# A change to a kernel

A Trainium2 kernel in Tile for eight cores. Each change is traced through the code before it is run; then its result is given, and at the end why.

## The reference

~~~python
import jax, jax.numpy as jnp
from jax import lax
import numpy as np
D_MODEL = 1024
BATCH = 1
SEQ = 2048
DEPTH = 1
GRID_W = 64
Q_BLOCK = 128
ROPE_THETA = 10000.0
EPS = 1e-6
D_MIX = D_MODEL
A_HEAD_DIM = 64
A_WIDTH = D_MIX // 2
A_HEADS = A_WIDTH // A_HEAD_DIM
A_KV_HEADS = 2
B_WIDTH = D_MIX - A_WIDTH
B_V_HEAD_DIM = 128
B_HEADS = B_WIDTH // B_V_HEAD_DIM
B_NOPE_DIM = 64
B_ROPE_DIM = 32
B_QK_DIM = B_NOPE_DIM + B_ROPE_DIM
B_Q_RANK = 384
B_KV_RANK = 256
_SIZES = (
    A_WIDTH,
    A_KV_HEADS * A_HEAD_DIM,
    A_KV_HEADS * A_HEAD_DIM,
    A_WIDTH,
    B_Q_RANK,
    B_KV_RANK,
    B_ROPE_DIM,
    B_WIDTH,
)
N_IN = int(sum(_SIZES))
_SPLITS = tuple(int(v) for v in np.cumsum(_SIZES)[:-1])
kernel_name = "hybrid_gqa_mla_parallel_groups"
def rms_norm(x, g):
    xf = x.astype(jnp.float32)
    y = xf * lax.rsqrt(jnp.mean(xf * xf, axis=-1, keepdims=True) + EPS)
    return (y * g.astype(jnp.float32)).astype(x.dtype)
def axial_rope_tables(seq_len, dim):
    rows = seq_len // GRID_W
    row = jnp.repeat(jnp.arange(rows, dtype=jnp.float32), GRID_W)
    col = jnp.tile(jnp.arange(GRID_W, dtype=jnp.float32), rows)
    half = dim // 2
    inv = 1.0 / (ROPE_THETA ** (jnp.arange(0, half, 2, dtype=jnp.float32) / half))
    ang_r = row[:, None] * inv[None, :]
    ang_c = col[:, None] * inv[None, :]
    return jnp.cos(ang_r), jnp.sin(ang_r), jnp.cos(ang_c), jnp.sin(ang_c)
def _rotate(xh, cos, sin):
    x1, x2 = jnp.split(xh, 2, axis=-1)
    return jnp.concatenate([x1 * cos - x2 * sin, x1 * sin + x2 * cos], axis=-1)
def apply_axial_rope(x, tables):
    cr, sr, cc, sc = tables
    xf = x.astype(jnp.float32)
    xr, xc = jnp.split(xf, 2, axis=-1)
    out = jnp.concatenate([_rotate(xr, cr, sr), _rotate(xc, cc, sc)], axis=-1)
    return out.astype(x.dtype)
def blocked_attention(q, k, v):
    bsz, n_heads, s_len, dk = q.shape
    n_kv = k.shape[1]
    grp = n_heads // n_kv
    dv = v.shape[-1]
    nb = s_len // Q_BLOCK
    scale = 1.0 / float(np.sqrt(dk))
    qb = q.reshape(bsz, n_kv, grp, nb, Q_BLOCK, dk).transpose(3, 0, 1, 2, 4, 5)
    def one_block(qblk):
        s = jnp.einsum('bkgqd,bksd->bkgqs', qblk, k).astype(jnp.float32) * scale
        p = jax.nn.softmax(s, axis=-1).astype(v.dtype)
        return jnp.einsum('bkgqs,bksd->bkgqd', p, v)
    out = lax.map(one_block, qb)
    out = out.transpose(1, 0, 4, 2, 3, 5)
    return out.reshape(bsz, s_len, n_heads * dv)
def setup_float32(seed: int = 0) -> dict:
    key = jax.random.key(0)
    ks = jax.random.split(key, 16)
    f32 = jnp.float32
    def w(k, shape, fan_in):
        return jax.random.normal(k, shape, f32) * (fan_in ** -0.5)
    def gain(k, shape):
        return 1.0 + 0.02 * jax.random.normal(k, shape, f32)
    return {
        "x": jax.random.normal(ks[0], (BATCH, SEQ, D_MODEL), f32),
        "norm_in": gain(ks[1], (DEPTH, D_MODEL)),
        "w_in": w(ks[2], (DEPTH, D_MODEL, N_IN), D_MODEL),
        "a_q_norm": gain(ks[3], (DEPTH, A_HEAD_DIM)),
        "a_k_norm": gain(ks[4], (DEPTH, A_HEAD_DIM)),
        "b_cq_norm": gain(ks[5], (DEPTH, B_Q_RANK)),
        "b_ckv_norm": gain(ks[6], (DEPTH, B_KV_RANK)),
        "w_uq": w(ks[7], (DEPTH, B_Q_RANK, B_HEADS * B_QK_DIM), B_Q_RANK),
        "w_ukv": w(ks[8], (DEPTH, B_KV_RANK, B_HEADS * (B_NOPE_DIM + B_V_HEAD_DIM)), B_KV_RANK),
        "b_q_norm": gain(ks[9], (DEPTH, B_QK_DIM)),
        "b_k_norm": gain(ks[10], (DEPTH, B_QK_DIM)),
        "w_out": w(ks[11], (DEPTH, D_MIX, D_MODEL), D_MIX),
    }
def reference_float32(x, norm_in, w_in, a_q_norm, a_k_norm, b_cq_norm, b_ckv_norm,
              w_uq, w_ukv, b_q_norm, b_k_norm, w_out):
    bsz, s_len, _ = x.shape
    rope_a = axial_rope_tables(s_len, A_HEAD_DIM)
    rope_b = axial_rope_tables(s_len, B_ROPE_DIM)
    h = x
    for l in range(DEPTH):
        xn = rms_norm(h, norm_in[l])
        proj = jnp.einsum('bsd,dn->bsn', xn, w_in[l])
        a_q, a_k, a_v, a_g, b_cq, b_ckv, b_kr, b_g = jnp.split(proj, _SPLITS, axis=-1)
        q = a_q.reshape(bsz, s_len, A_HEADS, A_HEAD_DIM).transpose(0, 2, 1, 3)
        k = a_k.reshape(bsz, s_len, A_KV_HEADS, A_HEAD_DIM).transpose(0, 2, 1, 3)
        v = a_v.reshape(bsz, s_len, A_KV_HEADS, A_HEAD_DIM).transpose(0, 2, 1, 3)
        q = apply_axial_rope(rms_norm(q, a_q_norm[l]), rope_a)
        k = apply_axial_rope(rms_norm(k, a_k_norm[l]), rope_a)
        y_a = blocked_attention(q, k, v)
        c_q = rms_norm(b_cq, b_cq_norm[l])
        c_kv = rms_norm(b_ckv, b_ckv_norm[l])
        qb = jnp.einsum('bsr,rn->bsn', c_q, w_uq[l]).reshape(bsz, s_len, B_HEADS, B_QK_DIM)
        kvb = jnp.einsum('bsr,rn->bsn', c_kv, w_ukv[l]).reshape(
            bsz, s_len, B_HEADS, B_NOPE_DIM + B_V_HEAD_DIM)
        k_nope, vb = jnp.split(kvb, [B_NOPE_DIM], axis=-1)
        k_rope = jnp.broadcast_to(b_kr[:, :, None, :], (bsz, s_len, B_HEADS, B_ROPE_DIM))
        kb = jnp.concatenate([k_nope, k_rope], axis=-1)
        qb = rms_norm(qb, b_q_norm[l]).transpose(0, 2, 1, 3)
        kb = rms_norm(kb, b_k_norm[l]).transpose(0, 2, 1, 3)
        qb = jnp.concatenate([qb[..., :B_NOPE_DIM],
                              apply_axial_rope(qb[..., B_NOPE_DIM:], rope_b)], axis=-1)
        kb = jnp.concatenate([kb[..., :B_NOPE_DIM],
                              apply_axial_rope(kb[..., B_NOPE_DIM:], rope_b)], axis=-1)
        vb = vb.transpose(0, 2, 1, 3)
        y_b = blocked_attention(qb, kb, vb)
        y = jnp.concatenate([y_a * jax.nn.silu(a_g), y_b * jax.nn.silu(b_g)], axis=-1)
        h = h + jnp.einsum('bsm,md->bsd', y, w_out[l])
    return h
_drawn_inputs = setup_float32
def setup_float32(seed=0):
    import zlib
    import numpy as np
    out = dict(_drawn_inputs(seed))
    spreads = {}
    factors = {'norm_in': 8.0,
     'a_q_norm': 8.0,
     'a_k_norm': 8.0,
     'b_cq_norm': 8.0,
     'b_ckv_norm': 8.0,
     'b_q_norm': 8.0,
     'b_k_norm': 8.0}
    for name, (base, spread) in spreads.items():
        noise = np.random.default_rng([zlib.crc32(name.encode()), seed]).standard_normal(out[name].shape)
        drawn = base * np.exp(spread * noise) if base else spread * noise
        out[name] = __import__('jax').numpy.asarray(drawn.astype(out[name].dtype))
    for name, factor in factors.items():
        out[name] = (out[name] * factor).astype(out[name].dtype)
    return out
def setup_inputs():
    return {k: jnp.asarray(v).astype(jnp.bfloat16) for k, v in setup_float32(0).items()}
def reference(**inputs):
    out = reference_float32(**{k: v.astype(jnp.float32) for k, v in inputs.items()})
    return jax.tree.map(lambda v: v.astype(jnp.bfloat16), out)
~~~

## The kernel

This version passes the check below.

~~~python
import numpy as np
import concourse.bass as bass
import concourse.tile as tile
from concourse import mybir
from concourse.libnrt import PhysicalAddress, get_dma_mask_from_physical, logical_to_physical_core_id
F32 = mybir.dt.float32
F16 = mybir.dt.float16
BF16 = mybir.dt.bfloat16
AF = mybir.ActivationFunctionType
ALU = mybir.AluOpType
AX = mybir.AxisListType
S = 2048
D = 1024
EPS = 1e-6
NH = 8
NB = 4
GRID_W = 64
VW = 2 * 65 + 4 * 129
def input_shard_spec():
    return {"x": (None, ("core_a", "core_b", "hbm"), None)}
def _rope_tables():
    def tab(dim):
        half = dim // 2
        inv = 1.0 / (10000.0 ** (np.arange(0, half, 2, dtype=np.float64) / half))
        tok = np.arange(S)
        row = (tok // GRID_W)[:, None] * inv[None, :]
        col = (tok % GRID_W)[:, None] * inv[None, :]
        c = np.concatenate([np.cos(row), np.cos(row), np.cos(col), np.cos(col)], 1)
        s = np.concatenate([-np.sin(row), np.sin(row), -np.sin(col), np.sin(col)], 1)
        return c, s
    ca, sa = tab(64)
    cb, sb = tab(32)
    t = np.concatenate([ca, sa, cb, sb], 1).astype(np.float32)
    return t.reshape(8, 2, 128, 192).transpose(0, 2, 1, 3).copy()
def kernel(tc, ins, outs):
    from contextlib import ExitStack
    with ExitStack() as es:
        _kernel(tc, ins, outs, es)
def _kernel(tc, ins, outs, es):
    nc = tc.nc
    groups = [list(range(8))]
    rope_d = nc.inline_tensor(_rope_tables().reshape(8 * 128, 384), name="rope_tab")
    id_d = nc.inline_tensor(np.eye(128, dtype=np.float16), name="ident16")
    import ml_dtypes
    idb_d = nc.inline_tensor(np.eye(128).astype(ml_dtypes.bfloat16), name="identb16")
    x, w_in, w_uq, w_ukv, w_out, out = ins["x"], ins["w_in"], ins["w_uq"], ins["w_ukv"], ins["w_out"], outs[0]
    cst = es.enter_context(tc.tile_pool(name="cst", bufs=1))
    wk = es.enter_context(tc.tile_pool(name="wk", bufs=2))
    ps = es.enter_context(tc.tile_pool(name="ps", bufs=1, space=bass.MemoryType.PSUM))
    PSB = {"s": 3, "p1": 2, "am": 3}
    def bank(tag, shape=(128, 512), dt=F32):
        tl = ps.tile(list(shape), dt, name="bk_" + tag, tag=tag, bufs=PSB[tag])
        i = min(range(PSB[tag]), key=lambda k: slots[tag][k])
        nm = tl[:].name
        last_use[nm] = slots[tag][i] + 0.06
        slot_of[nm] = (tag, i)
        return tl
    nc.scalar.preload_act_table_set("natural_log_exp_and_others")
    es.enter_context(tc.manual_schedule())
    free = {"pe": 0.0, "act": 0.0, "dve": 0.0, "pool": 0.0, "dma": 1.2}
    writes = {}
    last_use = {}
    stage_end = [0.0]
    def region(ap):
        pitch, n = ap.ap[0]
        off = ap.offset if isinstance(ap.offset, int) else 0
        ext = sum((c - 1) * abs(st) for st, c in ap.ap[1:]) + 1
        p0, f0 = off // pitch, off % pitch
        return p0, p0 + n, f0, f0 + ext
    def ready(ap):
        r, t = region(ap), 0.0
        for q, e in writes.get(ap.name, ()):
            if e > t and r[0] < q[1] and q[0] < r[1] and r[2] < q[3] and q[2] < r[3]:
                t = e
        return t
    def wrote(ap, e):
        w = writes.setdefault(ap.name, [])
        w.append((region(ap), e))
        if len(w) > 96:
            del w[0]
    def cols(ap):
        n = 1
        for d in ap.shape[1:]:
            n *= d
        return n
    class _Q:
        def __init__(self, eng, key):
            self._e, self._k = eng, key
        def __getattr__(self, nm):
            fn = getattr(self._e, nm)
            key = self._k
            def call(*args, **kw):
                aps = [v for v in list(args) + list(kw.values()) if isinstance(v, bass.AP)]
                outs_ = [aps[0]] + [kw[k] for k in ("accum_out",) if k in kw]
                ins_ = [v for v in aps if all(v is not o for o in outs_)]
                n = max(cols(v) for v in aps[:2])
                psum = any(v.name.startswith("bk_") for v in aps)
                wide = psum or any(v.dtype == F32 for v in aps)
                if key == "pe":
                    n = cols(kw["rhs"]) if "rhs" in kw else 128
                    d = n * (0.513e-3 if free["pe"] > 13.0 else 0.7e-3)
                elif key == "act":
                    d = 0.05 + n * 0.836e-3 + (0.093 if "accum_out" in kw else 0.0)
                elif key == "dve":
                    d = 0.068 + n * (1.042e-3 if wide else 0.522e-3)
                else:
                    d = 0.1 + n * (0.85e-3 if nm == "memset" else 2.1e-3)
                t = free[key]
                for v in ins_:
                    t = max(t, ready(v) + 0.06)
                for v in outs_:
                    t = max(t, last_use.get(v.name, 0.0) if key == "pe" else 0.0)
                free[key] = e = t + d
                for v in outs_:
                    wrote(v, e)
                for v in aps:
                    if v.name in slot_of:
                        tag, i = slot_of[v.name]
                        slots[tag][i] = max(slots[tag][i], e)
                stage_end[0] = max(stage_end[0], e)
                return fn(*args, **kw)
            return call
    slots = {k: [0.0] * v for k, v in PSB.items()}
    slot_of = {}
    V_, A_, P_, T_ = _Q(nc.vector, "dve"), _Q(nc.scalar, "act"), _Q(nc.gpsimd, "pool"), _Q(nc.tensor, "pe")
    SY_ = nc.sync
    def dma_in(dst, src, dur, after=-1.0):
        free["dma"] = max(free["dma"], after + 1.4) + dur
        wrote(dst, free["dma"] + 0.95)
        return SY_.dma_start(out=dst, in_=src)
    xb = cst.tile([128, 2, D], BF16, name="xb")
    gi = cst.tile([8, 128], BF16, name="gi")
    gm = cst.tile([5, 128], BF16, name="gm")
    ident = cst.tile([128, 128], F16, name="ident")
    identb = cst.tile([128, 128], BF16, name="identb")
    nc.scalar.dma_start(out=identb[:], in_=idb_d[:, :])
    nc.scalar.dma_start(out=gi[:], in_=ins["norm_in"][0, :].rearrange("(j p) -> j p", p=128))
    for t in range(2):
        dma_in(xb[:, t, :], x[0, t * 128:(t + 1) * 128, :], 0.8)
    nc.scalar.dma_start(out=ident[:], in_=id_d[:, :])
    W = cst.tile([128, 8, 2464], BF16, name="W")
    wv = w_in[0].rearrange("(j p) n -> p j n", p=128)
    def load_w(a, b, after=-1.0):
        for j in range(8):
            wrote(W[:, j, a:b], max(free["dma"], after + 1.4) + (b - a) * 0.0062 + 0.95)
        free["dma"] = max(free["dma"], after + 1.4) + (b - a) * 0.0062
        return nc.sync.dma_start(out=W[:, :, a:b], in_=wv[:, :, a:b])
    pid = nc.gpsimd.partition_id()
    rope = cst.tile([128, 2, 192], F32, name="rope")
    nc.gpsimd.dma_start(out=rope[:].rearrange("p t f -> p (t f)"), in_=rope_d[bass.ds(pid * 128, 128), :])
    nc.gpsimd.dma_start(out=gm[0:2, :], in_=ins["b_ckv_norm"][0, :].rearrange("(j p) -> j p", p=128))
    nc.gpsimd.dma_start(out=gm[2:5, :], in_=ins["b_cq_norm"][0, :].rearrange("(j p) -> j p", p=128))
    grow = cst.tile([1, 128], BF16, name="grow")
    growb = cst.tile([1, 192], BF16, name="growb")
    nc.sync.dma_start(out=grow[:, 64:128], in_=ins["a_k_norm"][:, :])
    nc.sync.dma_start(out=grow[:, 0:64], in_=ins["a_q_norm"][:, :])
    load_w(512, 768)
    load_w(0, 512)
    nc.sync.dma_start(out=growb[:, 96:192], in_=ins["b_k_norm"][:, :])
    nc.sync.dma_start(out=growb[:, 0:96], in_=ins["b_q_norm"][:, :])
    load_w(1664, 1952)
    wukv = cst.tile([128, 2, 768], BF16, name="wukv")
    dma_in(wukv[:], w_ukv[0].rearrange("(j p) n -> p j n", p=128), 1.2)
    wuq = cst.tile([128, 3, 384], BF16, name="wuq")
    wo = cst.tile([128, 8, D], BF16, name="wo")
    KA = cst.tile([128, 8, 2, 256], F16, name="KA")
    KB = cst.tile([128, 8, 4, 256], F16, name="KB")
    VA = cst.tile([128, 8, 2, 130], BF16, name="VA")
    VB = cst.tile([128, 8, 2, 516], BF16, name="VB")
    kaS = cst.tile([64, 2, 256], F16, name="kaS")
    kbS = cst.tile([96, 4, 256], F16, name="kbS")
    vaS = cst.tile([128, 2, 130], BF16, name="vaS")
    vbS = cst.tile([128, 2, 516], BF16, name="vbS")
    QA = cst.tile([128, 8, 256], F16, name="QA")
    QB = cst.tile([128, 4, 256], F16, name="QB")
    SG = cst.tile([128, 2, D], F32, name="SG")
    ZA = [cst.tile([128, 2, 128], F16, name=f"ZA{i}") for i in range(2)]
    ZB = [cst.tile([128, 128], F16, name=f"ZB{i}") for i in range(2)]
    ones1 = cst.tile([1, 128], BF16, name="ones1")
    epsb = cst.tile([128, 1], F32, name="epsb")
    ONES = float(np.array([0x3C003C00], np.uint32).view(np.float32)[0])
    wz = cst.tile([128, 512], BF16, name="wz")
    V_.memset(wz[:].bitcast(F32), 0.0)
    V_.memset(epsb[:], EPS)
    def warm(n, c=512):
        pwz = bank("am")
        for _ in range(n):
            T_.matmul(pwz[:, 0:c], lhsT=wz[:, 0:128], rhs=wz[:, 0:c], start=True, stop=True)
    warm(8)
    V_.memset(KA[64:128].rearrange("p a b c -> p (a b c)").bitcast(F32), ONES)
    V_.memset(ones1[:], 1.0)
    def fill(ap, val):
        P_.memset(ap.bitcast(F32), val)
    cc_cm = tc.collective(replica_groups=groups, shared_outs=[KA[0:64], VA[:], VB[:], KB[0:96]], sems=4)
    cc = cc_cm.__enter__()
    sm = cc.sems
    def bcast(i, dst, src, pat):
        free["dma"] = max(free["dma"], ready(src) + 0.6) + (1.46, 1.48, 5.87, 4.37)[i]
        wrote(dst, free["dma"] + 0.35)
        return cc.remote_dma_broadcast_einops(dst, src, remote_sem=sm[i], repeat="R p f -> S p R f")
    xT = cst.tile([128, 8, 256], F16, name="xT")
    gcol = cst.tile([128, 13], F32, name="gcol")
    gt = cst.tile([128, 320], F32, name="gt")
    pg = bank("s", (128, 8), BF16)
    ssx = cst.tile([128, 2], F32, name="ssx")
    rx = cst.tile([128, 2], F32, name="rx")
    lnx = cst.tile([128, 2], F32, name="lnx")
    rxs = {n: cst.tile([128, 2], F32, name=f"rx{n}") for n in (64, 256, 384)}
    nrx = cst.tile([128, 2], F32, name="nrx")
    pxt = [bank("am", (128, 8, 128), BF16) for t in range(2)]
    T_.transpose(pg[:], gi[:], identb[0:8, 0:8])
    V_.tensor_copy(gcol[:, 0:8], pg[:])
    for t in range(2):
        junk = wk.tile([128, D], BF16, name="junk", tag="junk")
        A_.activation(junk[:], xb[:, t, :], AF.Square, accum_out=ssx[:, t:t + 1])
    for t in range(2):
        pt = pxt[t]
        for j in range(8):
            T_.transpose(pt[:, j, :], xb[:, t, j * 128:(j + 1) * 128], identb[:])
        sl = slice(t * 128, (t + 1) * 128)
        for j0 in (0, 4):
            V_.tensor_tensor(xT[:, j0:j0 + 4, sl], pt[:, j0:j0 + 4, :], gcol[:, j0:j0 + 4].unsqueeze(2).to_broadcast([128, 4, 128]), op=ALU.mult)
    T16 = cst.tile([128, 2, 4, 2, 96], F16, name="T16")
    def mk_tables(idx, goff, n, rdim, coff):
        no = n - rdim
        if no:
            P_.tensor_copy(T16[:, :, idx, 0, 0:no], gt[:, goff:goff + no].unsqueeze(1).to_broadcast([128, 2, no]))
        P_.tensor_tensor(T16[:, :, idx, 0, no:n], rope[:, :, coff:coff + rdim],
                         gt[:, goff + no:goff + n].unsqueeze(1).to_broadcast([128, 2, rdim]), op=ALU.mult)
        c = rdim // 4
        for a in range(2):
            for b in range(2):
                o = (2 * a + b) * c
                so = goff + no + (2 * a + 1 - b) * c
                P_.tensor_tensor(T16[:, :, idx, 1, no + o:no + o + c], rope[:, :, coff + rdim + o:coff + rdim + o + c],
                                 gt[:, so:so + c].unsqueeze(1).to_broadcast([128, 2, c]), op=ALU.mult)
    pg2 = bank("s", (128, 128))
    T_.matmul(pg2[:], lhsT=ones1[:], rhs=grow[:], start=True, stop=True)
    A_.activation(lnx[:], ssx[:], AF.Ln, bias=epsb[:], scale=1.0 / D)
    A_.activation(rx[:], lnx[:], AF.Exp, scale=-0.5)
    A_.copy(gt[:, 64:128], pg2[:, 64:128])
    A_.activation(gt[:, 0:64], pg2[:, 0:64], AF.Copy, scale=0.125)
    mk_tables(1, 64, 64, 64, 0)
    mk_tables(0, 0, 64, 64, 0)
    for n in (64, 256, 384):
        V_.tensor_scalar_mul(rxs[n][:], rx[:], float(1.0 / np.sqrt(n)))
    V_.tensor_scalar_mul(lnx[:], lnx[:], -0.5)
    V_.tensor_scalar_mul(nrx[:], rx[:], -1.0)
    V_.memset(QA[64:128].rearrange("p a b -> p (a b)").bitcast(F32), 0.0)
    for t in range(2):
        V_.memset(vaS[:, t, :].rearrange("p (k c) -> p k c", c=65)[:, :, 64:65], -1.0)
        V_.memset(vbS[:, t, :].rearrange("p (k c) -> p k c", c=129)[:, :, 128:129], -1.0)
    def proj(ap, t, a, b):
        for j in range(8):
            T_.matmul(ap, lhsT=xT[:, j, t * 128:(t + 1) * 128], rhs=W[:, j, a:b], start=(j == 0), stop=(j == 7), skip_group_check=True)
    def proj_g(ap, t, a, b):
        for j in range(8):
            T_.matmul(ap, lhsT=xT[:, j, t * 128:(t + 1) * 128], rhs=W[:, j, a:b], start=(j == 0), stop=(j == 7), skip_group_check=True)
            if j % 2:
                yield "h"
    def rstd(ss, n, tag):
        r = wk.tile([128, n], F32, name="rstd", tag=tag)
        A_.activation(r[:], ss, AF.Ln, bias=epsb[:])
        A_.activation(r[:], r[:], AF.Exp, scale=-0.5)
        return r
    pA = bank("s", (128, 2, 256))
    for t in range(2):
        proj(pA[:, t, :], t, 512, 768)
    pq0 = bank("p1")
    proj(pq0[:], 0, 0, 512)
    pL = [bank("s", (128, 288)) for t in range(2)]
    proj(pL[0][:], 0, 1664, 1952)
    kv4 = pA[:].rearrange("p t (h d) -> p t h d", d=64)
    sqk = wk.tile([128, 2, 2, 64], F32, name="sqk", tag="sqk")
    for t in range(2):
        A_.activation(sqk[:, t], kv4[:, t, 0:2, :], AF.Square, scale=rxs[64][:, t:t + 1])
    ssk = wk.tile([128, 2, 2], F32, name="ssk", tag="ssk")
    V_.tensor_reduce(ssk[:], sqk[:], axis=AX.X, op=ALU.add)
    rk = wk.tile([128, 4], F32, name="rk", tag="rk")
    A_.activation(rk[:], ssk[:].rearrange("p t h -> p (t h)"), AF.Ln, bias=epsb[:])
    for t in range(2):
        A_.activation(rk[:, 2 * t:2 * t + 2], rk[:, 2 * t:2 * t + 2], AF.Exp, scale=-0.5, bias=lnx[:, t:t + 1])
    for t in range(2):
        A_.activation(vaS[:, t, :].rearrange("p (k c) -> p k c", c=65)[:, :, 0:64], kv4[:, t, 2:4, :], AF.Copy, scale=rx[:, t:t + 1])
    kn = wk.tile([128, 2, 2, 64], F16, name="kn", tag="kn")
    V_.tensor_tensor(kn[:], kv4[:, :, 0:2, :], rk[:].rearrange("p (t h) -> p t h", t=2).unsqueeze(3).to_broadcast([128, 2, 2, 64]), op=ALU.mult)
    ko = wk.tile([128, 2, 2, 64], F16, name="ko", tag="ko")
    kt2 = wk.tile([128, 2, 2, 64], F16, name="kt2", tag="kt2")
    V_.tensor_tensor(ko[:], kn[:], T16[:, :, 1, 0, 0:64].unsqueeze(2).to_broadcast([128, 2, 2, 64]), op=ALU.mult)
    for a in range(2):
        for b in range(2):
            o, so = (2 * a + b) * 16, (2 * a + 1 - b) * 16
            V_.tensor_tensor(kt2[:, :, :, o:o + 16], kn[:, :, :, so:so + 16],
                             T16[:, :, 1, 1, o:o + 16].unsqueeze(2).to_broadcast([128, 2, 2, 16]), op=ALU.mult)
    V_.tensor_tensor(ko[:], ko[:], kt2[:], op=ALU.add)
    def norm_rope(src, H, Dh, rdim, idx, t, o, rr, fast=False, sb=False, sqt=None):
        no = Dh - rdim
        sq = wk.tile([128, H, Dh], F32, name="sq", tag="sq")[:] if sqt is None else sqt[:].rearrange("p t h d -> p (t h) d")
        A_.activation(sq, src, AF.Square, scale=rxs[64][:, t:t + 1] if rr else float(Dh ** -0.5))
        yield "h", 1.2
        ss = wk.tile([128, H], F32, name="ss", tag="ss")
        V_.tensor_reduce(ss[:], sq, axis=AX.X, op=ALU.add)
        yield "h", 1.4
        r = wk.tile([128, H], F32, name="rq", tag="rq")
        A_.activation(r[:], ss[:], AF.Ln, bias=epsb[:])
        if rr:
            A_.activation(r[:], r[:], AF.Exp, scale=-0.5, bias=lnx[:, t:t + 1])
        else:
            A_.activation(r[:], r[:], AF.Exp, scale=-0.5)
        yield "h", 1.2
        E_ = V_ if fast else P_
        qn = wk.tile([128, H, Dh], F16, name="qn", tag="qn")
        (P_ if sb else V_).tensor_tensor(qn[:], src, r[:].unsqueeze(2).to_broadcast([128, H, Dh]), op=ALU.mult)
        yield None, (0.3 if sb else 1.0)
        E_.tensor_tensor(o, qn[:], T16[:, t, idx, 0, 0:Dh].unsqueeze(1).to_broadcast([128, H, Dh]), op=ALU.mult)
        t2 = wk.tile([128, H, rdim], F16, name="t2", tag="t2")
        t2v = t2[:].rearrange("p h (a b c) -> p h a b c", a=2, b=2)
        qv = qn[:, :, no:Dh].rearrange("p h (a b c) -> p h a b c", a=2, b=2)
        Ts = T16[:, t, idx, 1, no:Dh].rearrange("p (a b c) -> p a b c", a=2, b=2)
        for b in range(2):
            E_.tensor_tensor(t2v[:, :, :, b, :], qv[:, :, :, 1 - b, :], Ts[:, :, b, :].unsqueeze(1).to_broadcast([128, H, 2, rdim // 4]), op=ALU.mult)
        E_.tensor_tensor(o[:, :, no:Dh], o[:, :, no:Dh], t2[:], op=ALU.add)
        yield None, (1.3 if fast else 3.2)
    def run(g):
        for _ in g:
            pass
    def qa_half(t, g, src, fast=False):
        qo = wk.tile([128, 4, 64], F16, name="qo", tag="qo")
        yield from norm_rope(src.rearrange("p (h d) -> p h d", h=4), 4, 64, 64, 0, t, qo[:], True, fast, not fast)
        pt = bank("am", (64, 4, 128), F16)
        for h in range(4):
            T_.transpose(pt[:, h, :], qo[:, h, :], ident[:])
        A_.copy(QA[0:64, 4 * g:4 * g + 4, t * 128:(t + 1) * 128], pt[:])
        yield None
    q0s = cst.tile([128, 256], F32, name="q0s")
    gq0 = qa_half(0, 0, pq0[:, 0:256], True)
    next(gq0)
    A_.copy(q0s[:], pq0[:, 256:512])
    next(gq0)
    next(gq0)
    ptk = bank("am", (64, 2, 256), F16)
    for t in range(2):
        for h in range(2):
            T_.transpose(ptk[:, h, t * 128:(t + 1) * 128], ko[:, t, h, :], ident[:])
    ka_last = V_.tensor_copy(kaS[:], ptk[:])
    proj(pL[1][:], 1, 1664, 1952)
    warm(1)
    n0 = bcast(0, KA[0:64].rearrange("p r k t -> p r (k t)"), kaS[:].rearrange("p k t -> p (k t)"), None)
    n1 = bcast(1, VA[:].rearrange("p r t f -> p r (t f)"), vaS[:].rearrange("p t f -> p (t f)"), None)
    DEP = mybir.DependencyInfo(mybir.DependencyClass.Sync, mybir.DependencyReason.DATA)
    i1 = load_w(1280, 1664)
    i2 = dma_in(wuq[:], w_uq[0].rearrange("(j p) n -> p j n", p=128), 0.9)
    for ii in (i1, i2):
        tc.add_manual_dep(ii.ins, ka_last.ins.name, DEP, reason="loads behind the exchange")
    for z in ZA:
        fill(z[:].rearrange("p a b -> p (a b)"), 0.0)
    ssc = cst.tile([128, 2], F32, name="ssc")
    kr = cst.tile([128, 2, 32], F32, name="kr")
    sskr = cst.tile([128, 2], F32, name="sskr")
    rc = wk.tile([128, 2], F32, name="rc", tag="rc")
    cn = cst.tile([128, 2, 256], F16, name="cn")
    cT = cst.tile([128, 2, 2, 128], F16, name="cT")
    sq4 = cst.tile([128, 2, 4, 64], F32, name="sq4")
    knr = cst.tile([128, 2, 4, 64], F32, name="knr")
    krr = cst.tile([128, 2, 32], F32, name="krr")
    kr2 = cst.tile([128, 2, 32], F32, name="kr2")
    ss4 = cst.tile([128, 2, 4], F32, name="ss4")
    kb = cst.tile([128, 2, 4, 96], F16, name="kb")
    knn = cst.tile([128, 2, 4, 64], F16, name="knn")
    for t in range(2):
        sqc = wk.tile([128, 256], BF16, name="sqc", tag="junk")
        A_.activation(sqc[:], pL[t][:, 0:256], AF.Square, scale=rxs[256][:, t:t + 1], accum_out=ssc[:, t:t + 1])
    A_.activation(rc[:], ssc[:], AF.Ln, bias=epsb[:])
    for t in range(2):
        A_.activation(rc[:, t:t + 1], rc[:, t:t + 1], AF.Exp, scale=-0.5, bias=lnx[:, t:t + 1])
    pg2b = bank("am", (128, 192))
    pg3 = bank("s", (128, 5), BF16)
    T_.matmul(pg2b[:], lhsT=ones1[:], rhs=growb[:], start=True, stop=True)
    T_.transpose(pg3[:], gm[:], identb[0:5, 0:5])
    run(gq0)
    for t in range(2):
        A_.activation(cn[:, t, :], pL[t][:, 0:256], AF.Copy, scale=rc[:, t:t + 1])
    A_.copy(gcol[:, 8:13], pg3[:])
    A_.activation(gt[:, 128:224], pg2b[:, 0:96], AF.Copy, scale=float(1.0 / np.sqrt(96.0)))
    A_.copy(gt[:, 224:320], pg2b[:, 96:192])
    for t in range(2):
        A_.activation(kr[:, t, :], pL[t][:, 256:288], AF.Copy, scale=rx[:, t:t + 1])
    mk_tables(3, 224, 96, 32, 128)
    def lat():
        yield None, 0.3
        ptc = bank("am", (128, 2, 2, 128), F16)
        for t in range(2):
            for j in range(2):
                T_.transpose(ptc[:, t, j, :], cn[:, t, j * 128:(j + 1) * 128], ident[:])
        for j in range(2):
            A_.activation(cT[:, :, j, :], ptc[:, :, j, :], AF.Copy, scale=gcol[:, 8 + j:9 + j])
        P_.tensor_tensor(krr[:], kr[:], T16[:, :, 3, 0, 64:96], op=ALU.mult)
        for a in range(2):
            for b in range(2):
                o, so = (2 * a + b) * 8, (2 * a + 1 - b) * 8
                P_.tensor_tensor(kr2[:, :, o:o + 8], kr[:, :, so:so + 8], T16[:, :, 3, 1, 64 + o:64 + o + 8], op=ALU.mult)
        P_.tensor_tensor(krr[:], krr[:], kr2[:], op=ALU.add)
        yield None, 1.0
        for t in range(2):
            for i in range(2):
                pu = bank("am", (128, 384))
                for j in range(2):
                    T_.matmul(pu[:], lhsT=cT[:, t, j, :], rhs=wukv[:, j, i * 384:(i + 1) * 384], start=(j == 0), stop=(j == 1))
                puv = pu[:].rearrange("p (h d) -> p h d", h=2)
                A_.activation(sq4[:, t, 2 * i:2 * i + 2, :], puv[:, :, 0:64], AF.Square, scale=float(96.0 ** -0.5))
                A_.copy(vbS[:, t, 258 * i:258 * (i + 1)].rearrange("p (k c) -> p k c", c=129)[:, :, 0:128], puv[:, :, 64:192])
                A_.copy(knr[:, t, 2 * i:2 * i + 2, :], puv[:, :, 0:64])
                yield None, 0
        for t in range(2):
            sq3 = wk.tile([128, 32], F32, name="sq3", tag="sq3")
            A_.activation(sq3[:], kr[:, t, :], AF.Square, scale=float(96.0 ** -0.5), accum_out=sskr[:, t:t + 1])
        n2 = bcast(2, VB[:].rearrange("p r t f -> p r (t f)"), vbS[:].rearrange("p t f -> p (t f)"), None)
        V_.tensor_reduce(ss4[:], sq4[:], axis=AX.X, op=ALU.add)
        V_.tensor_tensor(ss4[:], ss4[:], sskr[:].unsqueeze(2).to_broadcast([128, 2, 4]), op=ALU.add)
        yield None, 1.2
        r4 = rstd(ss4[:].rearrange("p t h -> p (t h)"), 8, "r4")
        r4v = r4[:].rearrange("p (t h) -> p t h", t=2)
        yield None, 0.9
        V_.tensor_tensor(knn[:], knr[:], r4v.unsqueeze(3).to_broadcast([128, 2, 4, 64]), op=ALU.mult)
        P_.tensor_tensor(kb[:, :, :, 64:96], krr[:].unsqueeze(2).to_broadcast([128, 2, 4, 32]), r4v.unsqueeze(3).to_broadcast([128, 2, 4, 32]), op=ALU.mult)
        V_.tensor_tensor(kb[:, :, :, 0:64], knn[:], T16[:, :, 3, 0, 0:64].unsqueeze(2).to_broadcast([128, 2, 4, 64]), op=ALU.mult)
        fill(KB[96:128].rearrange("p a b c -> p (a b c)"), ONES)
        yield None, 1.6
        for t in range(2):
            pt3 = bank("am", (96, 4, 128), F16)
            for h in range(4):
                T_.transpose(pt3[:, h, :], kb[:, t, h, :], ident[:])
            kb_last = A_.copy(kbS[:, :, t * 128:(t + 1) * 128], pt3[:])
            yield None, 0
        n3 = bcast(3, KB[0:96].rearrange("p r k t -> p r (k t)"), kbS[:].rearrange("p k t -> p (k t)"), None)
        i1 = load_w(768, 1280)
        i2 = load_w(1952, 2464)
        i3 = dma_in(wo[:], w_out[0].rearrange("(j p) n -> p j n", p=128), 6.4)
        for ii in (i1, i2, i3):
            tc.add_manual_dep(ii.ins, kb_last.ins.name, DEP, reason="loads behind the exchange")
        cc.wait_inc(sm[2], n2, acquire=[VB[:]])
        cc.wait_inc(sm[3], n3, acquire=[KB[0:96]])
        cc_cm.__exit__(None, None, None)
        yield None
    cc.wait_inc(sm[0], n0, acquire=[KA[0:64]])
    cc.wait_inc(sm[1], n1, acquire=[VA[:]])
    sscq = cst.tile([128, 2], F32, name="sscq")
    def cq_path(t, fast=False):
        pc = bank("am", (128, 384))
        yield from proj_g(pc[:], t, 1280, 1664)
        A_.activation(wk.tile([128, 384], BF16, name="sqcq", tag="junk")[:], pc[:], AF.Square, scale=rxs[384][:, t:t + 1],
                      accum_out=sscq[:, t:t + 1])
        r = wk.tile([128, 1], F32, name="rcq", tag="rcq")
        A_.activation(r[:], sscq[:, t:t + 1], AF.Ln, bias=epsb[:])
        A_.activation(r[:], r[:], AF.Exp, scale=-0.5, bias=lnx[:, t:t + 1])
        cqn = wk.tile([128, 384], F16, name="cqn", tag="cqn")
        A_.activation(cqn[:], pc[:], AF.Copy, scale=r[:, 0:1])
        yield None, 2.2
        pt2 = bank("am", (128, 3, 128), F16)
        for j in range(3):
            T_.transpose(pt2[:, j, :], cqn[:, j * 128:(j + 1) * 128], ident[:])
        cqT = wk.tile([128, 3, 128], F16, name="cqT", tag="cqT")
        for j in range(3):
            A_.activation(cqT[:, j, :], pt2[:, j, :], AF.Copy, scale=gcol[:, 10 + j:11 + j])
        yield "a", 1.1
        pu = bank("am", (128, 384))
        for j in range(3):
            T_.matmul(pu[:], lhsT=cqT[:, j, :], rhs=wuq[:, j, :], start=(j == 0), stop=(j == 2))
        yield "h"
        qo = wk.tile([128, 4, 96], F16, name="qbo", tag="qbo")
        yield from norm_rope(pu[:].rearrange("p (h d) -> p h d", h=4), 4, 96, 32, 2, t, qo[:], False, fast)
        pt = bank("am", (96, 4, 128), F16)
        for h in range(4):
            T_.transpose(pt[:, h, :], qo[:, h, :], ident[:])
        A_.copy(QB[0:96, :, t * 128:(t + 1) * 128], pt[:])
        yield "a"
    def gate(t, i):
        pgt = bank("am")
        yield from proj_g(pgt[:], t, 768 if i == 0 else 1952, 1280 if i == 0 else 2464)
        gs = wk.tile([128, 512], F32, name="gs", tag="gs", bufs=3)
        yield "h", 0.3
        V_.tensor_scalar(gs[:], pgt[:], nrx[:, t:t + 1], 80.0, op0=ALU.mult, op1=ALU.min)
        yield None, 1.8
        e = wk.tile([128, 512], F32, name="ge", tag="ge")
        A_.activation(e[:], gs[:], AF.Exp)
        yield None
        A_.activation(e[:], e[:], AF.Ln, bias=1.0)
        yield None
        A_.activation(e[:], e[:], AF.Exp, scale=-1.0)
        P_.tensor_tensor(SG[:, t, i * 512:(i + 1) * 512], gs[:], e[:], op=ALU.mult)
        yield None
    units = []
    for t in range(2):
        units += [("A", t, g) for g in range(4)] + [("B", t, h) for h in range(4)]
    mx = {}
    def p1_seq():
        for u, (kind, t, g) in enumerate(units):
            for uu, nm in ((2, "q0b"), (4, "kb"), (4, "cq0"), (8, "qa1"), (12, "cq1")):
                if u == uu:
                    need(nm)
            H = 2 if kind == "A" else 1
            mx[u] = wk.tile([128, H, 4], F32, name="mx", tag="mx" + kind)
            for h in range(H):
                for c in range(4):
                    pb = bank("p1" if u or c % 2 else "s")
                    if kind == "A":
                        T_.matmul(pb[:], lhsT=QA[:, 2 * g + h, t * 128:(t + 1) * 128], rhs=KA[:, 2 * c:2 * c + 2, g // 2, :], start=True, stop=True)
                    else:
                        T_.matmul(pb[:], lhsT=QB[:, g, t * 128:(t + 1) * 128], rhs=KB[:, 2 * c:2 * c + 2, g, :], start=True, stop=True)
                    V_.tensor_reduce(mx[u][:, h, c:c + 1], pb[:], axis=AX.X, op=ALU.max)
                    if h == H - 1 and c == 3:
                        z = (ZA if kind == "A" else ZB)[u % 2]
                        if kind == "A":
                            V_.tensor_reduce(z[:, :, 64:65].rearrange("p h o -> p (h o)"), mx[u][:], axis=AX.X, op=ALU.max, negate=True)
                        else:
                            V_.tensor_reduce(z[:, 96:97], mx[u][:, 0, :], axis=AX.X, op=ALU.max, negate=True)
                    yield u
            pend.append([u, free["dve"] + 0.1])
    pend = []
    done = set()
    def p1_fin(u):
        kind, t, g = units[u]
        pm = bank("am")
        z = (ZA if kind == "A" else ZB)[u % 2]
        if kind == "A":
            for h in range(2):
                T_.matmul(pm[:, h * 128:(h + 1) * 128], lhsT=z[:, h, :], rhs=ident[:], start=True, stop=True)
            A_.copy(QA[64:65, 2 * g:2 * g + 2, t * 128:(t + 1) * 128], pm[64:65, 0:256].rearrange("p (h q) -> p h q", h=2))
        else:
            T_.matmul(pm[:, 0:128], lhsT=z[:], rhs=ident[:], start=True, stop=True)
            A_.copy(QB[96:97, g, t * 128:(t + 1) * 128], pm[96:97, 0:128])
        done.add(u)
    gen = p1_seq()
    p1_over = [False]
    pulls = [0]
    ends, tot = [], 0
    for kind, t, g in units:
        tot += 8 if kind == "A" else 4
        ends.append(tot)
    wants = {ends[1]: ("q0b",), ends[3]: ("kb", "cq0"), ends[7]: ("qa1",), ends[11]: ("cq1",)}
    def fin_z(now=False):
        if pend and (now or p1_over[0] or pend[0][1] <= free["pe"]):
            p1_fin(pend.pop(0)[0])
    def pull():
        if not p1_over[0]:
            try:
                next(gen)
                pulls[0] += 1
            except StopIteration:
                p1_over[0] = True
    def p1_stall():
        return min(slots["p1"]) - free["pe"]
    def may_pull(n):
        if p1_over[0]:
            return False
        if pulls[0] in ends and any(e[0] in wants.get(pulls[0], ()) for e in jobs):
            return False
        if pulls[0] > n + 8 + 6:
            return False
        return p1_stall() < 0.1
    def must_pull(n):
        m = min(n + 3, len(steps) - 1)
        return not p1_over[0] and pulls[0] < ends[steps[m][0]]
    def S_(u, j):
        kind, t, g = units[u]
        sp = bank("s")
        P = wk.tile([128, 4, 128], BF16, name="P", tag="P", bufs=4)
        if kind == "A":
            for tt in range(2):
                T_.matmul(sp[:, tt * 256:(tt + 1) * 256], lhsT=KA[:, j, g // 2, tt * 128:(tt + 1) * 128], rhs=QA[:, 2 * g:2 * g + 2, t * 128:(t + 1) * 128], start=True, stop=True)
        else:
            for i in range(4):
                r, tt = (j * 4 + i) // 2, i % 2
                T_.matmul(sp[:, i * 128:(i + 1) * 128], lhsT=KB[:, r, g, tt * 128:(tt + 1) * 128], rhs=QB[:, g, t * 128:(t + 1) * 128], start=True, stop=True)
        A_.activation(P[:].rearrange("p h q -> p (h q)"), sp[:], AF.Exp)
        return P
    accs = {}
    yn = cst.tile([128, D], F32, name="yn")
    y = {}
    def PV(u, j, P):
        kind, t, g = units[u]
        if j == 0:
            accs[u] = bank("am")
        acc = accs[u]
        for i in range(4):
            if kind == "A":
                tt, h = i // 2, i % 2
                T_.matmul(acc[:, h * 65:(h + 1) * 65], lhsT=P[:, i, :], rhs=VA[:, j, tt, (g // 2) * 65:(g // 2 + 1) * 65],
                          start=(j == 0 and i == 0), stop=(j == 7 and tt == 1), skip_group_check=True)
            else:
                kt = j * 4 + i
                T_.matmul(acc[:, 0:129], lhsT=P[:, i, :], rhs=VB[:, kt // 2, kt % 2, g * 129:(g + 1) * 129],
                          start=(kt == 0), stop=(kt == 15), skip_group_check=True)
    def fin_unit(u):
        kind, t, g = units[u]
        acc = accs[u]
        if t:
            need(f"g{t}{0 if kind == 'A' else 1}")
        if t not in y:
            y[t] = cst.tile([128, D], BF16, name=f"y{t}")
        rcp = wk.tile([128, 4], F32, name="rcp", tag="rcp")
        if kind == "A":
            av = acc[:, 0:130].rearrange("p (h c) -> p h c", c=65)
            V_.reciprocal(rcp[:, 0:2], av[:, :, 64])
            o = g * 128
            yt = wk.tile([128, 2, 64], F32, name="yt", tag="yt") if t else yn[:, o:o + 128].rearrange("p (h d) -> p h d", h=2)
            V_.tensor_tensor(yt[:] if t else yt, av[:, :, 0:64], rcp[:, 0:2].unsqueeze(2).to_broadcast([128, 2, 64]), op=ALU.mult)
            if t:
              P_.tensor_tensor(y[t][:, o:o + 128], yt[:].rearrange("p h d -> p (h d)"), SG[:, t, o:o + 128], op=ALU.mult)
        else:
            V_.reciprocal(rcp[:, 0:1], acc[:, 128:129])
            o = 512 + g * 128
            if t == 0:
              V_.tensor_scalar_mul(yn[:, o:o + 128], acc[:, 0:128], rcp[:, 0:1])
            else:
              V_.scalar_tensor_tensor(y[t][:, o:o + 128], acc[:, 0:128], rcp[:, 0:1], SG[:, t, o:o + 128], op0=ALU.mult, op1=ALU.mult)
    yT = {}
    def y_tr(t, j0, j1):
        if t not in yT:
            yT[t] = cst.tile([128, 8, 128], BF16, name=f"yT{t}")
        pt = bank("am", (128, j1 - j0, 128), BF16)
        for j in range(j0, j1):
            T_.transpose(pt[:, j - j0, :], y[t][:, j * 128:(j + 1) * 128], identb[:])
        A_.copy(yT[t][:, j0:j1, :], pt[:])
    obs = {}
    def o_add(t, i, po):
        if t not in obs:
            obs[t] = cst.tile([128, D], BF16, name=f"ob{t}")
        V_.tensor_tensor(obs[t][:, i * 512:(i + 1) * 512], po[:], xb[:, t, i * 512:(i + 1) * 512], op=ALU.add)
    def exchange(t):
        OB = W[:, :, t * D:(t + 1) * D]
        ov = out[0].rearrange("(r t p) f -> p r t f", r=8, t=2)
        with tc.collective(replica_groups=groups, shared_outs=[OB], sems=2) as c2:
            ns = []
            for i in range(2):
                ns.append(c2.remote_dma_broadcast_einops(OB[:, :, i * 512:(i + 1) * 512], obs[t][:, i * 512:(i + 1) * 512], remote_sem=c2.sems[i], repeat="R p f -> S p R f"))
            for i in range(2):
                c2.wait_inc(c2.sems[i], ns[i], acquire=[OB[:, :, i * 512:(i + 1) * 512]])
                for q in range(2):
                    nc.sync.dma_start(out=ov[:, 4 * q:4 * q + 4, t, i * 512:(i + 1) * 512], in_=OB[:, 4 * q:4 * q + 4, i * 512:(i + 1) * 512])
    fin_cc = []
    def open_last():
        cm = tc.collective(replica_groups=groups, shared_outs=[W[:, :, D:2 * D]], sems=2)
        fin_cc.append((cm, cm.__enter__()))
    def last_exchange():
        OB = W[:, :, D:2 * D]
        cm, c2 = fin_cc[0]
        ov = out[0].rearrange("(r t p) f -> p r t f", r=8, t=2)
        for arm in tc.SwitchCoreId([mybir.EngineType.Pool, mybir.EngineType.SP]):
            me = arm.logical % 8
            phys = [logical_to_physical_core_id(arm.logical - me + r, arm.node_id_4) for r in range(8)]
            masks = [get_dma_mask_from_physical(phys[r], phys[0]) for r in range(8)]
            if me == 0:
                c2.wait_entry_barrier(synchronizes=[OB])
                total = sum(bin(m).count("1") for m in masks[1:])
                for i in range(2):
                    sl = slice(i * 512, (i + 1) * 512)
                    nc.sync.dma_start(out=ov[:, 0, 1, sl], in_=obs[1][:, sl])
                for i in range(2):
                    sl = slice(i * 512, (i + 1) * 512)
                    c2.wait_inc(c2.sems[i], total, acquire=[OB[:, 1:8, sl]])
                    nc.sync.dma_start(out=ov[:, 1:4, 1, sl], in_=OB[:, 1:4, sl])
                    nc.sync.dma_start(out=ov[:, 4:8, 1, sl], in_=OB[:, 4:8, sl])
            else:
                dst = PhysicalAddress.from_phys(phys[0], node_id=arm.node_id_4)
                for i in range(2):
                    sl = slice(i * 512, (i + 1) * 512)
                    c2.remote_dma(OB[:, me, sl], obs[1][:, sl], remote_sem=c2.sems[i], pid=dst.pnc, routing_id=dst.rid, dma_engine_mask=masks[me])
        cm.__exit__(None, None, None)
    def out0():
        need("g00")
        need("g01")
        for i in range(4):
            P_.tensor_tensor(y[0][:, i * 256:(i + 1) * 256], yn[:, i * 256:(i + 1) * 256], SG[:, 0, i * 256:(i + 1) * 256], op=ALU.mult)
            yield None
        yield None, 2.0
        y_tr(0, 0, 4)
        yield None
        y_tr(0, 4, 8)
        yield "a", 1.2
        for i in range(2):
            po = bank("am")
            for j in range(8):
                T_.matmul(po[:], lhsT=yT[0][:, j, :], rhs=wo[:, j, i * 512:(i + 1) * 512], start=(j == 0), stop=(j == 7))
                if j % 2:
                    yield "h"
            o_add(0, i, po)
            yield "a"
        exchange(0)
        yield
        yield
        open_last()
        yield
    def q1_job():
        pq = bank("am")
        yield from proj_g(pq[:], 1, 0, 512)
        q1s = knr[:].rearrange("p t h d -> p (t h d)")
        A_.copy(q1s, pq[:])
        yield None, 0.3
        qo = knn[:].rearrange("p t h d -> p (t h) d")
        yield from norm_rope(q1s.rearrange("p (h d) -> p h d", h=8), 8, 64, 64, 0, 1, qo, True, False, True, sq4)
        yield None, 2.4
        for g in range(2):
            pt = bank("am", (64, 4, 128), F16)
            for h in range(4):
                T_.transpose(pt[:, h, :], qo[:, 4 * g + h, :], ident[:])
            A_.copy(QA[0:64, 4 * g:4 * g + 4, 128:256], pt[:])
            yield None, 0
    jobs = [("q0b", qa_half(0, 1, q0s[:])), ("kb", lat()), ("cq0", cq_path(0, True)), ("qa1", q1_job()), ("g00", gate(0, 0)),
            ("cq1", cq_path(1)), ("g01", gate(0, 1)), ("g10", gate(1, 0)), ("g11", gate(1, 1))]
    state = {nm: (None if nm in ("kb", "q0b") else "a") for nm, _ in jobs}
    turn = [0]
    due = {}
    first = {"cq0": ("", W[:, 7, 1280:1664]), "g00": ("kb", W[:, 7, 768:1280]), "g10": ("kb", W[:, 7, 768:1280]),
             "g01": ("kb", W[:, 7, 1952:2464]), "g11": ("kb", W[:, 7, 1952:2464])}
    def step_job(e):
        stage_end[0] = 0.0
        try:
            r = next(e[1])
            state[e[0]] = r[0] if isinstance(r, tuple) else r
            due[e[0]] = 0.0 if isinstance(r, tuple) and r[1] == 0 else stage_end[0] + 0.1
        except StopIteration:
            state[e[0]] = None
            jobs.remove(e)
    def work():
        held = any(state.get(e[0]) == "h" for e in jobs)
        for e in jobs[:3]:
            if e[0] not in due and e[0] in first:
                if any(f[0] == first[e[0]][0] for f in jobs):
                    continue
                due[e[0]] = ready(first[e[0]][1])
            if not (held and state.get(e[0]) == "a") and due.get(e[0], 0.0) <= free["pe"] + 0.1:
                step_job(e)
                return True
        return False
    def need(name):
        if any(e[0] == name for e in jobs):
            for e in list(jobs):
                while e in jobs and state.get(e[0]) == "h":
                    step_job(e)
            for e in list(jobs):
                while e in jobs and e[0] == name:
                    step_job(e)
    for z in ZB:
        fill(z[:], 0.0)
    fill(QB[96:128].rearrange("p a b -> p (a b)"), 0.0)
    mk_tables(2, 128, 96, 32, 128)
    steps = [(u, j) for u, (kind, t, g) in enumerate(units) for j in range(8 if kind == "A" else 4)]
    while 0 not in done:
        pull()
        if pulls[0] >= ends[0] and not pend:
            pull()
        k = 0
        while k < 3 and work():
            k += 1
        if pend:
            fin_z(True)
    LAG = 2
    Ps = {}
    po1 = [None, None]
    tail, tail2 = [], []
    def out1(js):
        for j in js:
            for i in range(2):
                if po1[i] is None:
                    po1[i] = bank("p1")
                T_.matmul(po1[i][:], lhsT=yT[1][:, j, :], rhs=wo[:, j, i * 512:(i + 1) * 512], start=(j == 0), stop=(j == 7), skip_group_check=True)
    for n in range(len(steps) + LAG):
        if n < len(steps):
            u, j = steps[n]
            while u not in done:
                if pend:
                    fin_z(True)
                else:
                    pull()
            Ps[n] = S_(u, j)
            fin_z()
            k = 0
            while must_pull(n) and k < 2:
                pull()
                k += 1
            while k < 2 and may_pull(n):
                pull()
                k += 1
        k = 0
        while k < (3 if n < 40 else 2) and work():
            k += 1
        if n >= LAG:
            u, j = steps[n - LAG]
            PV(u, j, Ps.pop(n - LAG))
            kind, t, g = units[u]
            if j == (7 if kind == "A" else 3):
                fin_unit(u)
                if u == 7:
                    jobs.append(("out0", out0()))
                    state["out0"] = None
                if t == 1:
                    tail.append((g, g + 1, n) if kind == "A" else (4 + g, 5 + g, n))
        if p1_over[0] and n < len(steps):
            if tail2 and n >= tail2[0][2] + 2:
                a, b, m = tail2.pop(0)
                out1(range(a, b))
            if tail and n >= tail[0][2] + 2:
                a, b, m = tail.pop(0)
                y_tr(1, a, b)
                tail2.append((a, b, n))
    while tail:
        a, b, m = tail.pop(0)
        y_tr(1, a, b)
        tail2.append((a, b, 0))
    for a, b, m in tail2:
        out1(range(a, b))
    for i in range(2):
        o_add(1, i, po1[i])
    last_exchange()
~~~

## The check

Each version is built for the chip and then run in the instruction-level simulator with its race detector on. The run must end, and the outputs must be finite and agree with the reference within bounds. A version can fail by a data race, a semaphore race, a deadlock, NaN or inf, wrong values, a read of memory that it has not written, or a refusal by the build. The simulator fills memory that was never written with NaN and refuses most reads of bytes that still belong to an earlier tile. Tile gives a tile its slot at its first write; tiles of one tag take their slots in the order in which the code first writes them, while other ready work may be reordered; a deadlock over slots is found when the kernel is built.

## Change 1, to the kernel above

~~~diff
--- before.py
+++ after.py
@@ -295,7 +295,7 @@
     V_.tensor_tensor(ko[:], ko[:], kt2[:], op=ALU.add)
     def norm_rope(src, H, Dh, rdim, idx, t, o, rr, fast=False, sb=False, sqt=None):
         no = Dh - rdim
-        sq = wk.tile([128, H, Dh], F32, name="sq", tag="sq")[:] if sqt is None else sqt[:].rearrange("p t h d -> p (t h) d")
+        sq = wk.tile([128, H, Dh], F32, name="sq", tag="sq")[:] if sqt is None else sqt.rearrange("p (h d) -> p h d", h=H)
         A_.activation(sq, src, AF.Square, scale=rxs[64][:, t:t + 1] if rr else float(Dh ** -0.5))
         yield "h", 1.2
         ss = wk.tile([128, H], F32, name="ss", tag="ss")
@@ -444,6 +444,7 @@
         yield None
     cc.wait_inc(sm[0], n0, acquire=[KA[0:64]])
     cc.wait_inc(sm[1], n1, acquire=[VA[:]])
+    y = {}
     sscq = cst.tile([128, 2], F32, name="sscq")
     def cq_path(t, fast=False):
         pc = bank("am", (128, 384))
@@ -576,7 +577,6 @@
         return P
     accs = {}
     yn = cst.tile([128, D], F32, name="yn")
-    y = {}
     def PV(u, j, P):
         kind, t, g = units[u]
         if j == 0:
@@ -694,11 +694,12 @@
     def q1_job():
         pq = bank("am")
         yield from proj_g(pq[:], 1, 0, 512)
-        q1s = knr[:].rearrange("p t h d -> p (t h d)")
+        q1s = SG[:, 1, 0:512]
+        y[1] = cst.tile([128, D], BF16, name="y1")
         A_.copy(q1s, pq[:])
         yield None, 0.3
-        qo = knn[:].rearrange("p t h d -> p (t h) d")
-        yield from norm_rope(q1s.rearrange("p (h d) -> p h d", h=8), 8, 64, 64, 0, 1, qo, True, False, True, sq4)
+        qo = y[1][:, 0:512].bitcast(F16).rearrange("p (h d) -> p h d", h=8)
+        yield from norm_rope(q1s.rearrange("p (h d) -> p h d", h=8), 8, 64, 64, 0, 1, qo, True, False, True, SG[:, 1, 512:1024])
         yield None, 2.4
         for g in range(2):
             pt = bank("am", (64, 4, 128), F16)
@@ -724,12 +725,13 @@
             jobs.remove(e)
     def work():
         held = any(state.get(e[0]) == "h" for e in jobs)
-        for e in jobs[:3]:
+        now = free["pe"] if done else max(free["pe"], min(slots["p1"]))
+        for e in jobs[:4]:
             if e[0] not in due and e[0] in first:
                 if any(f[0] == first[e[0]][0] for f in jobs):
                     continue
                 due[e[0]] = ready(first[e[0]][1])
-            if not (held and state.get(e[0]) == "a") and due.get(e[0], 0.0) <= free["pe"] + 0.1:
+            if not (held and state.get(e[0]) == "a") and due.get(e[0], 0.0) <= now + 0.1:
                 step_job(e)
                 return True
         return False
~~~

### Trace

1. The diff, hunk by hunk.
 - `norm_rope`: `sqt` is now an access pattern of [128, 512], viewed as "p (h d) -> p h d" with h=H.
 - `y = {}` moves above `cq_path`.
 - `q1_job`: the staging of q moves from `knr` to `SG[:, 1, 0:512]`, the rotated output from `knn` to the F16 view of `y[1][:, 0:512]`, and the squares from `sq4` to `SG[:, 1, 512:1024]`. It creates the tile "y1".
 - `work`: the window grows from `jobs[:3]` to `jobs[:4]`, and while `done` is empty the clock is `max(free["pe"], min(slots["p1"]))`.

2. `norm_rope`. Who else passes `sqt`? `qa_half` passes six flags after `idx, t, o` at most up to `sb`, and `cq_path` stops at `fast`, so only `q1_job` does. 512 columns with h=8 give [128, 8, 64], the shape of `src`. The output is F32 in SBUF, written by ScalarE and reduced by VectorE. All legal.

3. `y`. `fin_unit` does `if t not in y: y[t] = cst.tile(...)`. For t=1 the entry exists once `q1_job` has started, so there is one tile "y1", not two. Units 8 to 15 have t=1, and `p1_seq` calls `need("qa1")` at u=8, so no `fin_unit` of t=1 precedes the job. The tile existed before with the same size; SBUF does not grow.

4. Operands. `y[1][:, 0:512].bitcast(F16)` goes from 2 bytes to 2 bytes, giving 512 elements and [128, 8, 64]. Pool writes it in the four rotary operations, and PE transposes `qo[:, 4*g+h, :]` ([128, 64], F16) against `ident` (F16) into an F16 bank. Pool reads `q1s` from SBUF, never PSUM. The first access to each region is a write: `A_.copy(q1s, pq[:])`, the Square, then the multiply into `o`. Nothing unwritten is read. Columns 512:1024 of y1 are written by `fin_unit` for the B heads before `y_tr`.

5. Does a gate overwrite `SG[:, 1, :]` before qa1 has read it, or qa1 overwrite a finished gate? `gate(1, 0)` ends with a Pool write of `SG[:, 1, 0:512]`, `gate(1, 1)` of 512:1024. Tile orders the accesses as the code issues them, so the issue order decides.
 The list is q0b, kb, cq0, qa1, g00, cq1, g01, g10, g11. g10 sits at index 7 and enters a window of four only after four earlier jobs have left. With qa1 alive that means q0b, kb, cq0 and one of g00, cq1, g01.
 qa1 is at index 3, so it is in the window from the first call. Its state is "a", so it starts at the first moment no job is in "h", which comes when q0b passes its `qn` step. It then needs four projection yields, a copy and four stages to its last read of `q1s`.
 g00 and g01 are gated on kb being gone and on `ready(W[:, 7, ...])`. That load follows broadcasts modelled at 5.87 and 4.37, plus 512 × 0.0062 = 3.2. g10 also needs its own eight matmuls and five stages before its Pool write. qa1 precedes all of these in the scan. The forced path agrees: `need("g10")` runs in `fin_unit` of u=8, after `need("qa1")`. So the gate's writes come later in code.

6. Sharing with `lat`. Formerly `knr`, `knn`, `sq4` belonged to both; now qa1 starts early, while lat is live, and touches none of them. That overlap of lifetimes is exactly what the new buffers serve.

7. Slots of `ss`, `rq`, `qn`, `t2` (two each) with q0b, cq0 and qa1 alive together. Can a third tile wait for a reader that stands later on the same queue?
 q0b starts first and is in "h" through `ss` and `r`; cq0 and qa1 are "a" and wait. When q0b is past `qn`, its `ss` and `rq` have had all their readers issued. cq0 and qa1 can then both be in `norm_rope`: cq0 leaves "a" when nothing is held, and qa1 at `yield None, 0.3` may pass into "h" beside it. That is two tiles of each tag.
 For `qn`, q0b's readers are issued one step later, due at the modelled end of its Pool multiply. q0b is first in the scan, whereas cq0 must await `W[:, 7, 1280:1664]`, eight matmuls, a transpose and a second projection. Three live `qn` would need a Pool backlog longer than that chain. The queued tables and fills cost a few microseconds at most. `t2` is written and consumed within one step. No cycle is seen, though this is a timing estimate.

8. PSUM tag "am", three banks. The holders across yields are `accs[u]`, one job in "h", and one transient. qa1 holds `pq` only during its four "h" yields and enters from "a", so it does not start beside another holder. Its later "h" stages hold no bank. In `lat`, each `bank("am")` is filled and evacuated within one step. The bound of three stays.

9. The wider window and `out0`. When unit 7 ends at n=50 (48 steps plus lag 2), `out0` may be at index 3 behind g01, g10, g11. It first calls `need("g00")` and `need("g01")`. `exchange(0)` takes W columns 0:1024, which overlap g10's 768:1280. Is g10 always issued before it? `out0` reaches the exchange at about its 18th step. At two steps per n from 51 to 56 that is 12 at most, and `fin_unit(8)` at n=57 forces g10. qa1's read of W 0:512 is older still. `open_last` takes columns 1024:2048, which meet g11's 1952:2464; g11 stands before `out0` in the scan, and `out0` yields "a" or None between holds, so g11 gets its turn first. Its cover is weaker, but the early start of qa1 only lets g11 come sooner.

10. The clock `now`. It only makes jobs due sooner while no unit is done; every data dependency remains Tile's. Stepping kb sooner issues its broadcasts sooner, in the same order n2, n3, with the waits and `__exit__` after them. No semaphore changes.

11. QA columns 128:256 of rows 0:64 are now written earlier. Nobody else writes them, `p1_fin` writes row 64 only, and rows 64:128 were zeroed before. Units of t=0 read columns 0:128.

12. Weighing. The riskiest new access is qa1's use of `SG[:, 1, :]` against the gates of t=1; index 7 in the list, the `first` condition on kb and `need("qa1")` at u=8 close it. Second is the third `qn` tile, closed by q0b's place in the scan and cq0's long chain. The forecast is that the version passes.

Verdict before the run: it passes the check (chance of passing: 83 in 100).

### Result

The version passed the check.

## Why change 1 passed

A near version gave wrong values:

~~~text
AssertionError: relative error 1.001159e+00 > 2e-2
assert 1.0011594637030161 < 0.02
~~~

From that version to this one:

~~~diff
--- before.py
+++ after.py
@@ -296,5 +296,5 @@
     def norm_rope(src, H, Dh, rdim, idx, t, o, rr, fast=False, sb=False, sqt=None):
         no = Dh - rdim
-        sq = wk.tile([128, H, Dh], F32, name="sq", tag="sq")[:] if sqt is None else sqt[:].rearrange("p t h d -> p (t h) d")
+        sq = wk.tile([128, H, Dh], F32, name="sq", tag="sq")[:] if sqt is None else sqt.rearrange("p (h d) -> p h d", h=H)
         A_.activation(sq, src, AF.Square, scale=rxs[64][:, t:t + 1] if rr else float(Dh ** -0.5))
         yield "h", 1.2
@@ -445,4 +445,5 @@
     cc.wait_inc(sm[0], n0, acquire=[KA[0:64]])
     cc.wait_inc(sm[1], n1, acquire=[VA[:]])
+    y = {}
     sscq = cst.tile([128, 2], F32, name="sscq")
     def cq_path(t, fast=False):
@@ -577,5 +578,4 @@
     accs = {}
     yn = cst.tile([128, D], F32, name="yn")
-    y = {}
     def PV(u, j, P):
         kind, t, g = units[u]
@@ -695,9 +695,10 @@
         pq = bank("am")
         yield from proj_g(pq[:], 1, 0, 512)
-        q1s = knr[:].rearrange("p t h d -> p (t h d)")
+        q1s = SG[:, 1, 0:512]
+        y[1] = cst.tile([128, D], BF16, name="y1")
         A_.copy(q1s, pq[:])
         yield None, 0.3
-        qo = knn[:].rearrange("p t h d -> p (t h) d")
-        yield from norm_rope(q1s.rearrange("p (h d) -> p h d", h=8), 8, 64, 64, 0, 1, qo, True, False, True, sq4)
+        qo = y[1][:, 0:512].bitcast(F16).rearrange("p (h d) -> p h d", h=8)
+        yield from norm_rope(q1s.rearrange("p (h d) -> p h d", h=8), 8, 64, 64, 0, 1, qo, True, False, True, SG[:, 1, 512:1024])
         yield None, 2.4
         for g in range(2):
~~~

The easiest break is `q1_job` sharing buffers with `lat`. Under `for e in jobs[:4]`, qa1, fourth in the list, can start while kb is live. `lat` writes `knr` in its four `pu` steps and reads it only several yields later, in `V_.tensor_tensor(knn[:], knr[:], ...)`; `sq4` likewise waits for the `ss4` reduction.

The near version has the wide window but still stages q in `knr`, its squares in `sq4` and its rotated output in `knn`. Tile orders accesses as the code issues them, so an interleaved `A_.copy(q1s, pq[:])` is a legal, ordered overwrite: no race and finite values, but keys built from queries, or the reverse. That fits the message's relative error of about 1.0. Which buffer was overwritten first is not printed; `knr` is likely. The rule comes from the code.

Here `q1s = SG[:, 1, 0:512]`, the squares in `SG[:, 1, 512:1024]` and `qo = y[1][:, 0:512].bitcast(F16)` share nothing with `lat`. Their later writers, g10, g11 and the `fin_unit` calls for t=1, are issued after qa1; `need("qa1")` at u=8 backs this. In the passing kernel before the change, the same sharing was likely protected by `work`, the only code in which that kernel differs from the near version: `jobs[:3]` kept qa1 out until an earlier job had left.

On a chip. No chip run of this version is shown, and a pass in the simulator leaves that open.

The trace in hindsight. Step 6 decided it: qa1 overlaps `lat` and "touches none of them".

Step 2, "six flags": `qa_half` passes three after `qo[:]`. Step 4, "four rotary operations": only two write the y1 view; the other two write `t2`. Step 5, "q0b, kb, cq0 and one of": kb must have left, but the code also permits q0b, kb, g00 and cq1. Step 9, "ends at n=50": the last of 48 steps is index 47, so n=49; "12 at most": `work` runs twice at each n from 50 to 57 before `fin_unit(8)`, so 16, still under 18.

Step 7's third `qn` rested on a timing estimate, and step 9's cover for g11 was called weaker; the pass settles both for this build.

To carry over. When a scheduling window over interleaved generators is widened, list the scratch buffers that each pair of newly concurrent jobs shares, and check for a write by one between the other's write and last read, since tracking by issue order turns such reuse into wrong values and not a race.
